# A change to a kernel

A Trainium2 kernel in raw Bass. Each change is traced through the code before it is run; then its result is given, and at the end why.

## The inputs

From the reference program:

~~~python
D_MODEL = 1024
BATCH = 1
SEQ = 1024
DEPTH = 1
A_HEADS = 4
A_QK_DIM = 64
A_WIDTH = A_HEADS * 2 * A_QK_DIM
Q_BLOCK = 128
N_BUCKETS = 32
MAX_DISTANCE = 128
B_HEADS = 4
B_HEAD_DIM = 64
B_WIDTH = B_HEADS * B_HEAD_DIM
B_DECAY_LORA = 64
B_AAA_LORA = 64
B_GATE_LORA = 128
B_LNX_EPS = 64e-5
C_GROUPS = 4
C_GROUP_DIM = 64
C_WIDTH = C_GROUPS * C_GROUP_DIM
CHUNK = 128
A_COLS = 3 * A_WIDTH
B_COLS = 3 * B_WIDTH + B_DECAY_LORA + B_AAA_LORA + B_GATE_LORA
C_COLS = 2 * C_WIDTH
IN_COLS = A_COLS + B_COLS + C_COLS
MIX_WIDTH = A_WIDTH + B_WIDTH + C_WIDTH
N_EXPERTS = 64
TOP_K = 8
N_GROUPS = 8
TOPK_GROUPS = 4
EXPERTS_PER_GROUP = N_EXPERTS // N_GROUPS
D_EXPERT = 256
D_SHARED = 256
ROUTED_SCALE = 2.5
EXPERT_BLOCK = 256
RMS_EPS = 1e-6
kernel_name = 'hybrid_diffattn_rwkv7_gmlp_moe_block'
~~~

The reference program's inputs, by name, type and shape:

~~~text
x: float32 [1, 1024, 1024]
c: float32 [1, 1024]
w_ada: float32 [1, 1024, 6144]
b_ada: float32 [1, 6144]
norm_pre_mix: float32 [1, 1024]
norm_post_mix: float32 [1, 1024]
norm_pre_ffn: float32 [1, 1024]
norm_post_ffn: float32 [1, 1024]
w_in: float32 [1, 1024, 3072]
w_out: float32 [1, 1024, 1024]
rel_bias_table: float32 [32, 4]
diff_lambda: float32 [1, 4, 64]
diff_subln: float32 [1, 128]
rwkv_mu: float32 [1, 1024]
rwkv_w0: float32 [1, 256]
rwkv_w2: float32 [1, 64, 256]
rwkv_a0: float32 [1, 256]
rwkv_a2: float32 [1, 64, 256]
rwkv_g2: float32 [1, 128, 256]
rwkv_k_k: float32 [1, 256]
rwkv_k_a: float32 [1, 256]
rwkv_r_k: float32 [1, 4, 64]
rwkv_lnx_g: float32 [1, 256]
rwkv_lnx_b: float32 [1, 256]
gmlp_ln_g: float32 [1, 256]
gmlp_ln_b: float32 [1, 256]
gmlp_w_s: float32 [1, 4, 128, 128]
gmlp_b_s: float32 [1, 4, 128]
router_w: float32 [1, 1024, 64]
router_bias: float32 [1, 64]
exp_w1: float32 [1, 64, 1024, 256]
exp_w3: float32 [1, 64, 1024, 256]
exp_w2: float32 [1, 64, 256, 1024]
shared_w1: float32 [1, 1024, 256]
shared_w3: float32 [1, 1024, 256]
shared_w2: float32 [1, 256, 1024]
~~~

## The kernel

This version passes the check below. Parts that the changes do not touch are left out, as marked.

~~~python
import concourse.bass as bass
from concourse import mybir
from contextlib import ExitStack
import math
import numpy as np
F32 = mybir.dt.float32
F32R = mybir.dt.float32r
ALU = mybir.AluOpType
ACT = mybir.ActivationFunctionType
AX = mybir.AxisListType
P = 128
D = 1024
S = 1024
NT = S // P
KC = D // P
BANK = 512
AH, AQK = 4, 64
# ... lines 18 to 22 left out
A_COLS, B_COLS = 3 * AW, 3 * BW + 64 + 64 + 128
# ... lines 24 to 31 left out
class Steps:
    def __init__(self, eng, sem):
        self.eng, self.sem, self.n = eng, sem, 0
# ... lines 35 to 38 left out
    def restart(self):
        self.eng.sem_inc(self.sem, 1)
        self.eng.sem_clear(self.sem)
        self.n = 0
def project(nc, io, dr, keep):
# ... lines 44 to 47 left out
    HALF = 2 * D
    GELU_AT = lambda t: 5 + 4 * t
    ADA_AT = [u for u in range(5, 6 * UNITS) if u % 5 in (0, 2, 4)][:2 * KC]
    with ExitStack() as ctx:
        sb = lambda n, s, dt=F32: ctx.enter_context(nc.sbuf_tensor(n, s, dt))
        spent = keep["spent"]
        def sem(n):
            spent.append(ctx.enter_context(nc.semaphore(n)))
            return spent[-1]
        hT = [sb(f"hT_{n}", [P, KC, S], F32R) for n in ("high", "low")]
        hT_at = (nc.sbuf_base + 31) // 32 * 32 - 2 * KC * S * 4
        w_at = hT_at + 2 * KC * S * 4
        w_raw = [sb(f"w_raw{j}", [P, KC, BANK]) for j in range(2)]
        w_high = [sb(f"w_in_high{j}", [P, KC, BANK], F32R) for j in range(2)]
        w_low = [nc.alloc_sbuf_tensor_at(f"w_in_low{j}", [P, KC, BANK], F32R, offset=w_at + j * KC * BANK * 4) for j in range(2)]
        acc = [sb(f"ada_sum{j}", [P, HALF]) for j in range(2)]
# ... lines 64 to 77 left out
        ada_first = [nc.alloc_sbuf_tensor_at(f"w_ada{n}", [P, HALF], F32, offset=hT_at + n * HALF * 4) for n in range(KC)]
# ... lines 79 to 83 left out
        table_b = nc.alloc_sbuf_tensor_at("table_b", [N_BUCKETS + 1, AH, P], F32, offset=BIAS_AT)
        oh = nc.alloc_sbuf_tensor_at("onehot", [N_BUCKETS + 1, 3 * P], F32, offset=flat_at)
        table = nc.alloc_sbuf_tensor_at("table", [N_BUCKETS + 1, AH], F32, offset=flat_at + 3 * P * 4)
        full = [acc[0][:, n * BANK:(n + 1) * BANK] for n in (2, 3, 0, 1)]
        h_bank = lambda b, k: bank[6 + k % 2] if b and k >= 4 else bank[4 + k % 4]
        bias_rows = acc[0][:, 0:AH * 3 * P].rearrange("p (h n) -> p h n", h=AH)
# ... lines 90 to 100 left out
        x_rstd, xn_ready, x_mm, hT_high, hT_low = sem("x_rstd"), [sem(f"xn_ready{b}") for b in range(2)], sem("x_mm"), sem("hT_high_done"), sem("hT_low_done")
# ... lines 102 to 116 left out
        def _(sp):
# ... lines 118 to 146 left out
            sp.wait_ge(x_mm, 2 * KC)
# ... lines 148 to 166 left out
            for h in range(AH):
                src = bass.AP(by_dist.tensor, h * P * 3 * P + P - 1, [[3 * P - 1, P], [1, 2 * P]])
# ... lines 169 to 175 left out
        def _(pool):
# ... lines 177 to 189 left out
            pool.wait_ge(x_mm, KC)
# ... lines 191 to 200 left out
        def _(act):
# ... lines 202 to 205 left out
            def split(g, i):
                act.wait_ge(w_in[g % 2][i], g // 2 * 16 + 16)
                act.copy(w_high[g % 2][:, pieces[i], :], w_raw[g % 2][:, pieces[i], :]).then_inc(high_done, 1)
            def x_squares(t):
                act.wait_ge(x_in[t], 16)
                step.then(act.activation(acc[1][:, 0:D], x[t], ACT.Square, accum_out=xs[:, 0, t:t + 1]))
# ... lines 212 to 223 left out
            for b in range(2):
                for k in range(KC):
                    if b == 0:
                        act.wait_ge(mod_ready, 1 + k // 4)
                    act.wait_ge(x_mm, b * KC + k + 1)
# ... lines 229 to 282 left out
        def _(dve):
# ... lines 284 to 297 left out
            def ada_add(part, k, src):
                a = acc[part % 2][:]
# ... lines 300 to 305 left out
            def ada_first_add(n, cs, k):
                a, src = acc[0][:, cs], ada_first[k][:, cs]
# ... lines 308 to 314 left out
            def low(g, i):
                dve.wait_ge(high_done, g * 4 + i + 1)
                tt(w_low[g % 2][:, pieces[i], :], w_raw[g % 2][:, pieces[i], :], w_high[g % 2][:, pieces[i], :], ALU.subtract).then_inc(low_done, 1)
# ... lines 318 to 434 left out
        def _(pe):
# ... lines 436 to 439 left out
            def first_column_sums(part, ps):
                for n in range((part.stop - part.start) // P):
                    at = part.start + n * P
                    q = mm(ps[:, n:n + 1], acc[0][:, at:at + P], one[:], start=True, stop=True)
                q.then_inc(ada_mm, 1)
            def column_sums(part, ps, at):
                pe.wait_ge(ada_sum, part * KC)
                for n in range(2 * KC):
                    q = mm(ps[:, at + n:at + n + 1], acc[part % 2][:, n * P:(n + 1) * P], one[:], start=True, stop=True)
                q.then_inc(ada_mm, 1)
            def transpose_x(b, k):
# ... lines 451 to 455 left out
                q.then_inc(x_mm, 1)
# ... lines 457 to 464 left out
            def unit_step(u, k):
                g, n = u // UNITS, u % UNITS
                w = (w_high[g % 2], w_low[g % 2])
# ... lines 468 to 507 left out
                t, at = divmod(u + 1 - GELU_AT(0), 4)
                if 1 <= t <= NT and at == 0:
                    if t == 1:
                        pe.wait_ge(wsT_done, 1)
                    pe.wait_ge(v_ready, t)
                    if t > 1:
                        pe.wait_ge(yc_ready, t - 1)
                    for c in range(CG):
                        q = mm(ps_s[:, c * CD:(c + 1) * CD], w_sT[:, c, :], z[:, t - 1, CW + c * CD:CW + (c + 1) * CD], start=True, stop=True)
                    q.then_inc(sv_mm, 1)
                if u == 3 * UNITS - 1:
                    column_sums(1, ps_m, 0)
                if u == 5 * UNITS - 1:
                    column_sums(2, ps_m, 2 * KC)
                if u == 5 * UNITS + 3:
                    pe.wait_ge(mod_ready, 3)
                    pe.transpose(ps_m[0:4 * KC, P:2 * P], mod[:], ident[:]).then_inc(mod_T, 1)
                if 5 * UNITS <= u < 5 * UNITS + AH:
                    h = u - 5 * UNITS
                    if h == 0:
                        pe.wait_ge(table_done, 2)
                        pe.wait_ge(yc_ready, NT)
                    else:
                        pe.wait_ge(bias_rows_ready, h)
                    mm(ps_s[:, 0:3 * P], table_b[:, h, :], oh[:], start=True, stop=True).then_inc(bias_mm, 1)
def load_exp_and_ln(nc, act):
    act.add_instruction(mybir.InstLoadActFuncSet(act_func_set_id=EXP_AND_LN, name=nc.get_next_instruction_name(),
                                                 engine=mybir.EngineType.Activation))
def attend(nc, io, dr, keep):
    with ExitStack() as ctx:
        sb = lambda n, s: ctx.enter_context(nc.sbuf_tensor(n, s, F32))
        cleared, keep["spent"] = keep["spent"], []
        spent = keep["spent"]
        def sem(n):
            spent.append(ctx.enter_context(nc.semaphore(n)))
            return spent[-1]
        ident, qT, kT, v, bias = keep["ident"], keep["qT"], keep["kT"], keep["v"], keep["bias"]
        lp, lam = sb("lambda_par", [P, 4, AQK]), sb("lambda", [P, 4])
        gain = sb("subln", [P, 2 * AQK])
        p = [[sb(f"p{b}{m}", [P, (S, S // 2)[b]]) for m in range(2)] for b in range(2)]
        attn = [sb(f"attn{b}", [P, (S, S // 2)[b]]) for b in range(2)]
        aT = [sb(f"attnT{b}", [P, (NT, NT // 2)[b], P]) for b in range(2)]
# ... lines 550 to 555 stand in the diff
        ps_t, ps_o = (ctx.enter_context(nc.psum_tensor(n, [P, BANK], F32)) for n in ("ps_attnT", "ps_o"))
        consts_in, lam_dot, lam_exp, dve_step, act_step = (sem(n) for n in (
            "att_consts_in", "lam_dot", "lam_exp", "att_dve_step", "att_act_step"))
# ... lines 559 to 564 stand in the diff
        N = len(ITEMS)
        halves = lambda n: [(a, min(a + 4, n + 1)) for a in range(0, n + 1, 4)]
        halves_to = lambda i: sum(len(halves(n)) for _, n in ITEMS[:i])
        block = ctx.enter_context(nc.Block())
        @block.gpsimd
        def _(pool):
            for s in cleared:
                pool.sem_clear(s)
        @block.sync
        def _(sp):
            sp.dma_start(lp[:], io["diff_lambda"].rearrange("l a b -> l (a b)").partition_broadcast(P)).then_inc(consts_in, 16)
            sp.dma_start(gain[:], io["diff_subln"][0:1, :].partition_broadcast(P)).then_inc(consts_in, 16)
# ... lines 577 to 588 stand in the diff
            step = Steps(act, act_step)
            def exponentials(i):
                L = (ITEMS[i][1] + 1) * P
                act.wait_ge(s_max, i + 1)
                if i >= 2:
                    act.wait_ge(a_ready, i - 1)
                for m in range(2):
                    q = act.activation(p[i % 2][m][:, 0:L], ps_s[i % 2][:, m, 0:L], ACT.Exp, bias=st[i % 4][:, m:m + 1],
                                       accum_out=st[i % 4][:, 2 + m:3 + m])
                q.then_inc(s_exp, 1)
            def copy_half(i, x):
                a, z = halves(ITEMS[i][1])[x]
                act.wait_ge(t_mm, halves_to(i) + x + 1)
                if i >= 2:
                    act.wait_ge(o_mm, i - 1)
                act.copy(aT[i % 2][:, a:z, :], ps_t[:, 0:(z - a) * P].rearrange("p (a n) -> p a n", n=P)).then_inc(t_read, 1)
            def stats(i):
                s = st[i % 4]
                act.wait_ge(o_mm, i + 1)
                act.activation(s[:, 5:6], s[:, 2:3], ACT.Square, scale=math.sqrt(RMS_EPS))
                step.then(act.activation(junk[:], ps_o[:, 0:P], ACT.Square, accum_out=s[:, 8:9]))
                step.then(act.activation(s[:, 9:10], s[:, 8:9], ACT.Ln, scale=1.0 / P, bias=s[:, 5:6]))
                act.activation(s[:, 10:11], s[:, 9:10], ACT.Exp, scale=-0.5).then_inc(o_rstd, 1)
            for r in range(N + 3):
                if 2 <= r < N + 2:
                    copy_half(r - 2, 0)
                if r >= 3:
                    stats(r - 3)
                if 2 <= r < N + 2 and ITEMS[r - 2][1] >= 4:
                    copy_half(r - 2, 1)
                if r < N:
                    exponentials(r)
                if r == 0:
                    act.wait_ge(lam_dot, 1)
                    act.activation(lam[:, 2:4], lam[:, 0:2], ACT.Exp).then_inc(lam_exp, 1)
        @block.vector
# ... lines 625 to 630 stand in the diff
                h, n = ITEMS[i]
                L = (n + 1) * P
                w = min(L, 2 * P)
                dve.wait_ge(s_mm, i + 1)
                if i >= 4:
                    dve.wait_ge(o_ready, i - 3)
                near = ps_s[i % 2][:, :, L - w:L]
                step.then(tt(near, near, bias[:, h, 2 * P - w:2 * P].unsqueeze(1).to_broadcast([P, 2, w]), ALU.add))
                dve.tensor_reduce(st[i % 4][:, 0:2], ps_s[i % 2][:, :, 0:L], AX.X, ALU.max, negate=True).then_inc(s_max, 1)
            def lambdas():
                dve.wait_ge(consts_in, 32)
                step.then(tt(lp[:, 0, :], lp[:, 0, :], lp[:, 1, :], ALU.mult))
                step.then(tt(lp[:, 2, :], lp[:, 2, :], lp[:, 3, :], ALU.mult))
                step.then(dve.tensor_reduce(lam[:, 0:1], lp[:, 0, :], AX.X, ALU.add))
                dve.tensor_reduce(lam[:, 1:2], lp[:, 2, :], AX.X, ALU.add).then_inc(lam_dot, 1)
                step.then(ts(gain[:], gain[:], 1.0 - LAMBDA_INIT, None, ALU.mult))
                dve.wait_ge(lam_exp, 1)
                step.then(tt(lam[:, 0:1], lam[:, 3:4], lam[:, 2:3], ALU.subtract))
                step.then(ts(lam[:, 0:1], lam[:, 0:1], -LAMBDA_INIT, None, ALU.add))
            def combine(i):
                L, s, a = (ITEMS[i][1] + 1) * P, st[i % 4], attn[i % 2]
                dve.wait_ge(s_exp, i + 1)
                if i >= 2:
                    dve.wait_ge(t_mm, halves_to(i - 1))
                step.then(dve.reciprocal(s[:, 4:5], s[:, 3:4]))
                step.then(stt(s[:, 4:5], s[:, 2:3], lam[:, 0:1], s[:, 4:5], ALU.mult, ALU.mult))
                stt(a[:, 0:L], p[i % 2][1][:, 0:L], s[:, 4:5], p[i % 2][0][:, 0:L], ALU.mult, ALU.add).then_inc(a_ready, 1)
            def normed(i):
                dve.wait_ge(o_rstd, i + 1)
                if i >= 2:
                    dve.wait_ge(o_out[i % 2], 16 * (i // 2))
                stt(o[i % 2][:], ps_o[:, 0:P], st[i % 4][:, 10:11], gain[:], ALU.mult, ALU.mult).then_inc(o_ready, 1)
            for r in range(N + 3):
                if r < N:
                    row_max(r)
                if r == 0:
                    lambdas()
                if r >= 3:
                    normed(r - 3)
                if 1 <= r <= N:
                    combine(r - 1)
        @block.tensor
# ... lines 673 to 712 left out
class Chunk:
    def __init__(self, sb, j):
# ... lines 715 to 725 left out
        self.ys, self.yq, self.yo = f("y", BW), f("y_sq", BW), f("y_out", BW)
# ... lines 727 to 737 left out
def rwkv(nc, io, dr, keep):
    HALF = math.exp(-0.5)
    with ExitStack() as ctx:
        sb = lambda n, s: ctx.enter_context(nc.sbuf_tensor(n, s, F32))
        cleared, keep["spent"] = keep["spent"], []
        spent = keep["spent"]
        def sem(n):
            spent.append(ctx.enter_context(nc.semaphore(n)))
            return spent[-1]
# ... lines 747 to 763 left out
        y_out = [sem(f"y_out{j}") for j in range(2)]
# ... lines 765 to 772 left out
        ta_mm, taT_ready, U_mm, U_ready, state_mm, state_ready, Y_mm, y_copy, y_var, y_rstd, y_ready = (sem(n) for n in (
            "ta_mm", "taT_ready", "U_mm", "U_ready", "state_mm", "state_ready", "Y_mm", "y_copy", "y_var", "y_rstd", "y_ready"))
# ... lines 775 to 791 left out
        at_mm = lambda c, k, e: (c * 7 + k) * 2 + e + 1
# ... lines 793 to 799 left out
        def _(sp):
            sp.wait_ge(keep["rwkv_in"], 16 * 14)
            sp.sem_inc(ready, 1)
            def store(c):
                sp.wait_ge(y_ready, c + 1)
                sp.dma_start(dr["ymix"][c * P:(c + 1) * P, AW:AW + BW], chunk[c % 2].yo[:]).then_inc(y_out[c % 2], 16)
# ... lines 806 to 808 left out
            for t in range(2):
                sp.wait_ge(y_out[t], 16)
# ... lines 811 to 814 left out
            for j in range(2):
                sp.wait_ge(y_out[j], 16 * NT // 2)
        @block.gpsimd
        def _(pool):
# ... lines 819 to 832 left out
            def bonus_value(c):
                w = chunk[c % 2]
                pool.wait_ge(bonus, c + 1)
                if c >= 2:
                    pool.wait_ge(y_ready, c - 1)
# ... lines 838 to 849 left out
        def _(act):
# ... lines 851 to 856 left out
            def copy_pow(c, k, e):
                dst = (pow2, pow4, pow8, None, pow2, pow4)[k]
                act.wait_ge(inv_mm, at_mm(c, k, e))
# ... lines 860 to 887 left out
            def copy_y(c):
                act.wait_ge(Y_mm, c + 1)
                if c >= 2:
                    act.wait_ge(y_ready, c - 1)
# ... lines 892 to 921 left out
            def copy_gate(c):
                act.wait_ge(lora_mm, c + 1)
                if c >= 6:
                    act.wait_ge(y_ready, c - 5)
# ... lines 926 to 989 left out
        def _(dve):
# ... lines 991 to 998 left out
            dve.sem_inc(state_ready, 1)
            dve.wait_ge(ready, 1)
            def add(c, k, e):
                w = chunk[c % 2]
                dst, src = (w.inv[:, heads(e), :], sums(e)) if k < 4 else (rhs_half(w, e), rhs_sums(e))
                dve.wait_ge(inv_mm, at_mm(c, k, e))
# ... lines 1005 to 1100 left out
            def y_final(c):
# ... lines 1102 to 1106 left out
                if c >= 2:
                    dve.wait_ge(y_out[c % 2], c // 2 * 16)
                tt(w.yo[:], w.ys[:], w.vb[:], ALU.add).then_inc(y_ready, 1)
# ... lines 1110 to 1385 left out
BLOCKS = E + (S * TOP_K - E) // P
# ... lines 1387 to 1391 left out
SLOTS_AT = 20640
XG_AT = [118944, 118944 + 4352, 165536, 165536 + 4352]
LISTS = S // P
# ... lines 1395 to 1412 left out
def norm_route_experts(nc, io, dr, keep, out):
    with ExitStack() as ctx:
        ends = {}
        def sb(n, s, dt=F32):
            made = ctx.enter_context(nc.sbuf_tensor(n, s, dt))
            ends[n] = nc.sbuf_base
            return made
        sem = lambda n: ctx.enter_context(nc.semaphore(n))
# ... lines 1421 to 1428 left out
        slot1_at = keep["parts_at"] + KC * D * 4
        post, scale, shift = (nc.alloc_sbuf_tensor_at(n, [P, D], F32, offset=slot1_at + j * D * 4) for j, n in enumerate(("post_scale", "scale2", "shift2")))
        e_bias = sb("router_bias", [P, E])
        ones, strict, before = sb("ones", [P, P]), sb("strict", [P, P]), sb("group_before", [P, NG, NG])
# ... lines 1433 to 1440 left out
        part = lambda n, s, offset: nc.alloc_sbuf_tensor_at(n, s, F32R, offset=offset)
        row_at = lambda n: ends[n] - D * 4
        w_out_s = [part("w_out_high", [P, KC, D], keep["parts_at"]), part("w_out_low", [P, KC, D], W_OUT_AT)]
# ... lines 1444 to 1448 left out
        cnt, more, nblk, end, ind, nbc = sb("counts", [E, 1]), sb("more", [E, 8]), sb("n_blocks", [E, 1]), sb("end", [E, 1]), sb("ended", [E, NB]), sb("nbc", [E, P])
# ... lines 1450 to 1452 left out
        consts_in, weights_in, zero_done, zero_out, dve_step, act_step = (sem(n) for n in (
            "r_consts_in", "r_weights_in", "r_zero_done", "r_zero_out", "r_dve_step", "r_act_step"))
        x_in, x2_out, h2_out = ([sem(f"{n}{j}") for j in range(2)] for n in ("r_x_in", "x2_out", "h2_out"))
        ym_in, acc_out, idx, idx_ready = keep["ym_in"], keep["acc_out"], keep["idx"], keep["idx_ready"]
        yT_high, yT_low, wo_high, wo_low, ws_high, ws_low, h2T_cast, h2T_low = (sem(n) for n in (
            "r_yT_high", "r_yT_low", "r_wo_high", "r_wo_low", "r_ws_high", "r_ws_low", "r_h2T_high", "r_h2T_low"))
        half_mm, yT_mm, proj_mm, up_mm, hT_mm, pos_mm, route_mm, aT_mm, down_mm = (sem(n) for n in (
# ... lines 1460 to 1481 left out
        def _(sp):
# ... lines 1483 to 1499 left out
            sp.wait_ge(zero_done, 1)
            sp.dma_start(dr["h2"][S:S + P, 0:D], lane[0].ysh[:]).then_inc(zero_out, 16)
            sp.dma_start(dr["h2"][S:S + P, D:], lane[0].ysh[:, 0:E]).then_inc(zero_out, 16)
            sp.dma_start(dr["acc"][S:S + P, :], lane[0].ysh[:]).then_inc(zero_out, 16)
            sp.dma_start(dr["lists"], io["c_lists"]).then_inc(lists_in, 16)
            for r in range(-1, NT + 2):
# ... lines 1506 to 1527 left out
                if r >= 2:
                    t = r - 2
                    sp.wait_ge(ysh_done, 2 * t + 2)
                    sp.dma_start(dr["acc"][rows(t), :], lane[t % 2].ysh[:]).then_inc(acc_out[t % 2], 16)
            for landed in (*x2_out, *h2_out):
                sp.wait_ge(landed, nth(NT))
            sp.wait_ge(zero_out, 48)
# ... lines 1535 to 1538 left out
        def _(pool):
# ... lines 1540 to 1544 left out
            for t in range(NT):
                w = lane[t % 2]
                pool.wait_ge(pos_done, t + 1)
                for n in range(TOP_K):
                    pool.indirect_dma_start(flat, bass.IndirectOffsetOnAxis(ap=w.dest[:, n:n + 1], axis=0), ids[:, t:t + 1], None).then_inc(lists_out[t % 2], 16)
# ... lines 1550 to 1554 left out
            pool.indirect_dma_start(list_rows[:], None, dr["lists"], bass.IndirectOffsetOnAxis(ap=row[:], axis=0)).then_inc(rows_in, 16)
# ... lines 1556 to 1561 left out
            for n in range(4):
                pool.wait_ge(idx_ready, n + 1)
                pool.indirect_dma_start(keep["xg"][n][:], None, dr["h2"], bass.IndirectOffsetOnAxis(ap=idx[n][:, 1:2], axis=0),
                                         bounds_check=S - 1, oob_is_err=False).then_inc(xg_in[n], 16)
            stage["gpsimd"](pool)
        @block.scalar
        def _(act):
# ... lines 1569 to 1593 left out
            def h_copy(t):
                w = lane[t % 2]
                act.wait_ge(hT_mm, t + 1)
                if t >= 2:
                    act.wait_ge(up_mm, t - 1)
# ... lines 1599 to 1613 left out
            def shared_out(t):
                w = lane[t % 2]
                if t == 0:
                    act.wait_ge(zero_out, 48)
# ... lines 1618 to 1622 left out
            def split_first():
                act.wait_ge(w13_in[0], 64)
                for which, k in PIECES:
                    act.copy(stage["w13_s"][0][0][:, which, k], stage["w13"][:, 0, which, k]).then_inc(stage["w_high"], 1)
# ... lines 1627 to 1672 left out
        def _(dve):
            step = Steps(dve, dve_step)
            tt, ts, stt = dve.tensor_tensor, dve.tensor_scalar, dve.scalar_tensor_tensor
            dve.memset(lane[0].ysh[:], 0.0).then_inc(zero_done, 1)
# ... lines 1677 to 1713 left out
            def shared_arg(t):
                w = lane[t % 2]
                dve.wait_ge(up_mm, t + 1)
# ... lines 1717 to 1802 left out
            def first_rows():
                dve.wait_ge(rows_T, 1)
                step.then(dve.tensor_copy(lists[:, 0:P], ps_c[:, 0:P]))
                for j in range(1, 4):
                    dve.tensor_copy(idx[j][:, 1:2], lists[:, j:j + 1]).then_inc(idx_ready, 1)
            def first_row():
                dve.wait_ge(first_in, 16)
                dve.tensor_copy(idx[0][:, 1:2], first[:]).then_inc(idx_ready, 1)
            def split_first(pieces):
                for n in pieces:
                    which, k = PIECES[n]
                    dve.wait_ge(stage["w_high"], n + 1)
                    tt(stage["w13_s"][0][1][:, which, k], stage["w13"][:, 0, which, k], stage["w13_s"][0][0][:, which, k],
                       ALU.subtract).then_inc(stage["w_low"], 1)
# ... lines 1817 to 1893 left out
        def _(pe):
# ... lines 1895 to 1938 left out
            def up(t, steps):
# ... lines 1940 to 1952 left out
                if steps[-1] == KC - 1:
                    q.then_inc(up_mm, 1)
# ... lines 1955 to 2034 left out
            mm(ps_b[:, 2 * E + 1:2 * E + 2], ind[:, 0:P], nblk[:], start=True, stop=True)
            mm(ps_a[:, NB:2 * NB], slot_step[:], ind[:], start=True, stop=True).then_inc(sched_mm, 1)
            transpose_act(NT - 2)
            down(NT - 2)
            transpose_act(NT - 1)
            down(NT - 1)
            pe.wait_ge(rows_in, 16)
            pe.transpose(ps_c[:, 0:P], list_rows[:], ident[:]).then_inc(rows_T, 1)
            stage["tensor"](pe)
def experts(nc, io, dr, keep, out, ctx):
    DE = D + E
    sem = lambda n: ctx.enter_context(nc.semaphore(n))
    ident, tab, lists, tab_done, x2_out = keep["ident"], keep["tab"], keep["list_ids"], keep["tab_done"], keep["x2_out"]
    raw = keep["w_experts"]
    w13 = raw[:, :, 0:2 * KC * F].rearrange("p s (a k f) -> p s a k f", a=2, k=KC)
    w2 = raw[:, :, 2 * KC * F:].rearrange("p s (k d) -> p s k d", k=FC)
    def at(n, s, offset, dt=F32):
        return nc.alloc_sbuf_tensor_at(n, s, dt, offset=offset)
    idx, xg, acc_out = keep["idx"], keep["xg"], keep["acc_out"]
    row = DE * 4
    xg01, xg23 = XG_AT[0], XG_AT[2]
    w2_s = [keep["w2_high"], at("w2_low", [P, FC, D], xg01 + 2 * row, F32R)]
    sg = at("act", [P, F], xg01 + 2 * row + 4 * BANK * 4)
    y1_at = xg01 + 2 * row + 4 * BANK * 4 + F * 4
    half1 = y1_at + 2 * D * 4
    small = xg23 + 2 * row + 5 * D * 4
    w13_at = W_OUT_AT - P * 4
    xT = [at("xT_high", [P, KC, P], y1_at + D * 4, F32R), at("xT_low", [P, KC, P], small - D * 4, F32R)]
    w13_s = [[at(f"w13_{n}0", [P, 2, KC, F], w13_at + j * 4 * D * 4, F32R) for j, n in enumerate(("high", "low"))],
             [at("w13_high1", [P, 2, KC, F], half1, F32R), at("w13_low1", [P, 2, KC, F], xg23 + 2 * row, F32R)]]
    y = [at("y_rows0", [P, D], half1 + 4 * D * 4), at("y_rows1", [P, D], y1_at)]
    assert half1 + 5 * D * 4 <= xg23
    aT_s = [at("actT_high", [P, FC, P], w13_at + 8 * D * 4, F32R), keep["actT_low"]]
    wslot = [at(f"slot_w{j}", [P, 1], small + j * 32) for j in range(4)]
    assert small + 4 * 32 <= w13_at and w13_at + 8 * D * 4 + FC * P * 4 < 224 * 1024
    banks = keep["rbank"]
    k8 = lambda x: x.rearrange("p b (k n) -> p (b k) n", k=KC // 2)
    ps_x, ps_y, ps_h = banks[:, 0:2, :], banks[:, 2:4, :], banks[:, 4, :]
    ps_a = banks[:, 5, 0:FC * P].rearrange("p (k n) -> p k n", k=FC)
    list_turns = lists[:, 0:NB // 4 * 4].rearrange("p (n c) -> p c n", c=4)
    held = sem("held")
    w13_in, w2_in = keep["w13_in"], keep["w2_in"]
    w13_ready, w2_ready = sem("w13_ready"), sem("w2_ready")
# ... lines 2078 to 2093 stand in the diff
        return eng.value_load(tab[0:1, ENDS + E - 1:ENDS + E], min_val=E, max_val=BLOCKS)
    def expert_of(eng, n):
        return eng.value_load(tab[0:1, bass.ds(n, 1)], min_val=0, max_val=E - 1)
    def slot_of(eng, n):
        return eng.value_load(tab[0:1, bass.ds(n + NB, 1)], min_val=0, max_val=SLOTS - 1)
    def sync(sp):
        def load(e, s, turn, after):
            if after is not None:
                sp.wait_ge(w_low, sp.value_load(tab[0:1, bass.ds(after + ENDS4, 1)], min_val=4, max_val=4 * BLOCKS))
            if after is not None or s >= PREFETCHED:
                load_up(sp, io, keep, e, s)
            if after is not None or s:
                before = (s - 1) % SLOTS
                sp.wait_ge(w2_in[before], turn * 32 + (32 if s else 0))
                sp.sem_inc(w2_ready, 1)
            if after is not None:
                sp.wait_ge(d_low, sp.value_load(tab[0:1, bass.ds(after + ENDS, 1)], min_val=1, max_val=BLOCKS))
            if after is not None or s >= PREFETCHED:
                load_down(sp, io, keep, e, s)
            sp.wait_ge(w13_in[s], turn * 64 + 64)
            sp.sem_inc(w13_ready, 1)
        for s in range(SLOTS):
            load(s, s, 0, None)
        sp.wait_ge(tab_done, 1)
        with sp.Fori(1, E // SLOTS) as i:
            for s in range(SLOTS):
                load(i * SLOTS + s, s, i, i * SLOTS + s - SLOTS)
        sp.wait_ge(w2_in[SLOTS - 1], E // SLOTS * 32)
        sp.sem_inc(w2_ready, 1)
        for half in range(2):
            sp.wait_ge(w_low, sp.value_load(tab[0:1, ENDS4 + E - SLOTS + 1 + half:ENDS4 + E - SLOTS + 2 + half], min_val=4, max_val=4 * BLOCKS))
            for t in range(4 * half, 4 * half + 4):
# ... lines 2126 to 2134 stand in the diff
        sp.wait_ge(outs, 16 * NT)
# ... lines 2136 to 2142 stand in the diff
            pool.indirect_dma_start(xg[j][:], None, dr["h2"], bass.IndirectOffsetOnAxis(ap=idx[j][:, 1:2], axis=0),
                                     bounds_check=S - 1, oob_is_err=False).then_inc(xg_in[j], 16)
        for j in range(2):
            pool.wait_ge(acc_out[j], 8 * NT)
        with pool.Fori(0, TURNS) as i:
            with pool.If(nb > i * 4):
                for j in range(4):
                    b = i * 4 + j
# ... lines 2151 to 2163 stand in the diff
        def x_copy(n, j):
            act.wait_ge(x_mm, n + 1)
            act.copy(xT[0][:], k8(ps_x)).then_inc(x_copied, 1)
            act.copy(wslot[j][:], xg[j][:, bass.ds(expert_of(act, n) + D, 1)]).then_inc(xw_ready, 1)
        def split(n, par, which):
            e, w = expert_of(act, n), slot_of(act, n)
            act.wait_ge(w13_ready, e + 1)
            for a in which:
                act.copy(w13_s[par][0][:, a], w13[:, bass.ds(w, 1), a].squeeze(1)).then_inc(w_high, 2)
        def down_operands(n):
            act.wait_ge(at_mm, n + 1)
            act.copy(aT_s[0][:], ps_a).then_inc(aT_high, 1)
            e, w = expert_of(act, n), slot_of(act, n)
            act.wait_ge(w2_ready, e + 1)
            act.wait_ge(dn_mm, n + 1)
            act.copy(w2_s[0][:], w2[:, bass.ds(w, 1)].squeeze(1)).then_inc(d_high, 1)
        def silu(n):
            act.wait_ge(up_mm, n + 1)
            act.activation(sg[:], ps_h[:, 0:F], ACT.Silu).then_inc(silu_done, 1)
        def y_copy(n, j):
            act.wait_ge(y_free, n + 3)
            act.wait_ge(dn_mm, n + 2)
            act.copy(y[j % 2][:].rearrange("p (b n) -> p b n", b=2), ps_y).then_inc(y_ready, 1)
        x_copy(0, 0)
        act.wait_ge(x2_out[1], 8 * NT)
        split(1, 1, range(2))
        act.wait_ge(acc_out[0], 8 * NT)
        silu(0)
        x_copy(1, 1)
        split(2, 0, range(1))
        act.wait_ge(acc_out[1], 8 * NT)
        with act.Fori(0, TURNS) as i:
            with act.If(nb > i * 4):
                for j in range(4):
                    b = i * 4 + j
                    down_operands(b)
                    y_copy(b - 1, (j + 3) % 4)
                    split(b + 2, j % 2, range(1, 2))
                    act.wait_ge(act_ready, b + 1)
                    silu(b + 1)
                    x_copy(b + 2, (j + 2) % 4)
                    split(b + 3, (j + 1) % 2, range(1))
        y_copy((nb + 3) // 4 * 4 - 1, 3)
        load_exp_and_ln(nc, act)
# ... lines 2208 to 2214 stand in the diff
    def vector(dve):
        dve.wait_ge(tab_done, 1)
        nb = n_blocks(dve)
        def indices(i, j):
            dve.wait_ge(y_free, i * 4 + j + 1)
            dve.tensor_copy(idx[j][:], list_turns[:, j, bass.ds(i, 2)]).then_inc(idx_ready, 1)
        def split_rest(n, par, which):
            w = slot_of(dve, n)
            for a in which:
                dve.wait_ge(w_high, n * 4 + 2 * a + 2)
                dve.tensor_tensor(w13_s[par][1][:, a], w13[:, bass.ds(w, 1), a].squeeze(1), w13_s[par][0][:, a],
                                  ALU.subtract).then_inc(w_low, 2)
        def act_rest(n):
            dve.wait_ge(aT_high, n + 1)
            dve.tensor_tensor(aT_s[1][:], ps_a, aT_s[0][:], ALU.subtract).then_inc(aT_ready, 1)
        def down_rest(n):
            w = slot_of(dve, n)
            dve.wait_ge(d_high, n + 1)
            dve.tensor_tensor(w2_s[1][:], w2[:, bass.ds(w, 1)].squeeze(1), w2_s[0][:], ALU.subtract).then_inc(d_low, 1)
        def x_rest(n):
            dve.wait_ge(x_copied, n + 1)
            dve.tensor_tensor(xT[1][:], k8(ps_x), xT[0][:], ALU.subtract).then_inc(x_low, 1)
        def activate(n, j):
            dve.wait_ge(silu_done, n + 1)
            dve.wait_ge(xw_ready, n + 1)
            dve.scalar_tensor_tensor(sg[:], sg[:], wslot[j][:], ps_h[:, F:2 * F], ALU.mult, ALU.mult).then_inc(act_ready, 1)
        x_rest(0)
        split_rest(1, 1, range(2))
        activate(0, 0)
        x_rest(1)
        with dve.Fori(0, TURNS) as i:
            with dve.If(nb > i * 4):
                for j in range(4):
                    b = i * 4 + j
                    split_rest(b + 2, j % 2, range(1))
                    act_rest(b)
                    indices(i, j)
                    down_rest(b)
                    split_rest(b + 2, j % 2, range(1, 2))
                    activate(b + 1, (j + 1) % 4)
                    x_rest(b + 2)
        dve.wait_ge(y_ready, (nb + 3) // 4 * 4 + 1)
# ... lines 2257 to 2262 stand in the diff
            if t + 1 < NT:
                times_post(t + 1)
            dve.wait_ge(keep["x2_in"][t // 4], 64)
            dve.wait_ge(posted, t + 1)
            dve.wait_ge(f_rstd, t + 1)
            dve.scalar_tensor_tensor(x2[t], acc_post[t][:], f_st[:, t, 2:3], x2[t], ALU.mult, ALU.add).then_inc(sums, 1)
    def tensor(pe):
        pe.wait_ge(tab_done, 1)
        nb = n_blocks(pe)
        pe.sem_inc(dn_mm, 1)
        def x_transpose(n, j, turn):
            pe.wait_ge(xg_in[j], turn * 16 + 16)
            for k in range(KC):
                q = pe.transpose(ps_x[:, k // 4, (k % 4) * P:(k % 4 + 1) * P], xg[j][:, 0:D].rearrange("p (c k) -> p k c", k=KC)[:, k, :], ident[:])
            q.then_inc(x_mm, 1)
        def up(n, par):
            pe.wait_ge(x_copied, n + 1)
            pe.wait_ge(w_high, n * 4 + 4)
            up_pass(n, par, 0, 0)
            pe.wait_ge(w_low, n * 4 + 4)
            up_pass(n, par, 0, 1)
            pe.wait_ge(x_low, n + 1)
            up_pass(n, par, 1, 0).then_inc(up_mm, 1)
        def up_pass(n, par, a, z):
            for k in range(KC):
                q = pe.matmul(ps_h.rearrange("p (a n) -> p a n", a=2), xT[a][:, k, :], w13_s[par][z][:, :, k, :],
                              start=(k + a + z == 0), stop=(k == KC - 1 and a == 1))
            return q
        def down(n):
            pe.wait_ge(y_ready, n + 1)
            pe.wait_ge(d_high, n + 1)
            down_pass(0, 0)
            pe.wait_ge(aT_ready, n + 1)
            down_pass(1, 0)
            pe.wait_ge(d_low, n + 1)
            down_pass(0, 1).then_inc(dn_mm, 1)
        def down_pass(a, z):
            for half in range(2):
                for k in range(FC):
                    q = pe.matmul(ps_y[:, half, :], aT_s[a][:, k, :], w2_s[z][:, k, half * BANK:(half + 1) * BANK],
                                  start=(k + a + z == 0), stop=(k == FC - 1 and z == 1))
            return q
# ... lines 2305 to 2308 left out
        with pe.Fori(0, TURNS) as i:
            with pe.If(nb > i * 4):
                for j in range(4):
                    b = i * 4 + j
                    pe.wait_ge(act_ready, b + 1)
                    for k in range(FC):
                        q = pe.transpose(ps_a[:, k, :], sg[:].rearrange("p (c k) -> p k c", k=FC)[:, k, :], ident[:])
                    q.then_inc(at_mm, 1)
# ... lines 2317 to 2319 left out
    return {"sync": sync, "gpsimd": gpsimd, "scalar": scalar, "vector": vector, "tensor": tensor,
            "w13_s": w13_s, "w13": w13, "w_high": w_high, "w_low": w_low}
def load_up(eng, io, keep, e, s):
    w13 = keep["w_experts"][:, s, 0:2 * KC * F].rearrange("p (a k f) -> p a k f", a=2, k=KC)
    for which, name in enumerate(("exp_w1", "exp_w3")):
        view = io[name][0].rearrange("e (p k) f -> e p k f", p=P)[bass.ds(e, 1)].squeeze(0)
# ... lines 2326 to 2328 left out
def load_down(eng, io, keep, e, s):
    w2 = keep["w_experts"][:, s, 2 * KC * F:].rearrange("p (k d) -> p k d", k=FC)
    view = io["exp_w2"][0].rearrange("e (p k) d -> e p k d", p=P)[bass.ds(e, 1)].squeeze(0)
# ... lines 2332 to 2338 left out
def constants():
# ... lines 2340 to 2349 left out
    return {
# ... lines 2351 to 2359 left out
        "c_thresholds": f(np.broadcast_to([-1] + [P * n for n in range(1, S // P)], (E, 8))),
# ... lines 2361 to 2365 left out
        "c_empty": f(S + np.arange(P)[:, None]),
        "c_lists": f(np.broadcast_to(S + np.arange(P)[None, :], (E * LISTS + 1, P))),
        "c_list_at": f(np.arange(E)[None, :] * S + 1),
        "c_halves": f(-math.exp(-0.5) * np.concatenate([s < SUB, s >= SUB], 1)),
    }
def build(nc, io, out, dr):
    with ExitStack() as ctx:
        sb = lambda n, s: ctx.enter_context(nc.sbuf_tensor(n, s, F32))
        w2_high = ctx.enter_context(nc.sbuf_tensor("w2_high", [P, FC, D], F32R))
        keep = {"spent": [], "w2_high": w2_high, "ident": sb("ident", [P, P])}
# ... lines 2376 to 2378 left out
        with ExitStack() as qkv:
            for n, s in (("qT", [P, AH, S]), ("kT", [P, AH, S]), ("v", [P, NT, AW])):
                keep[n] = qkv.enter_context(nc.sbuf_tensor(n, s, F32))
            keep["bias"] = nc.alloc_sbuf_tensor_at("bias", [P, AH, 2 * P], F32, offset=BIAS_AT)
# ... lines 2383 to 2385 left out
            for n, s in (("wa0", [P, 2 * BW]), ("k_k", [P, BW]), ("k_a", [P, BW]), ("r_k", [P, BW]), ("lnx_g", [P, BW]),
                         ("lnx_b", [P, BW]), ("wa2", [P, 2 * BW]), ("g2", [P, BW]), ("mask4", [P, 4, SUB]), ("masks", [P, 4, SUB]), ("cum_m", [P, P]),
                         ("halves_m", [P, 2])):
                keep["rwkv"][n] = nc.alloc_sbuf_tensor_at(n, s, F32, offset=at)
                at += 4 * math.prod(s[1:])
            keep["mixed"] = [nc.alloc_sbuf_tensor_at(f"p_mixed{j}", [P, B_COLS], F32, offset=MIXED_AT + j * B_COLS * 4) for j in range(NT)]
# ... lines 2392 to 2396 left out
        keep["actT_low"] = nc.alloc_sbuf_tensor_at("actT_low", [P, FC, second_half], F32R, offset=keep["upper_at"])[:, :, 0:P]
        keep["tab"] = ctx.enter_context(nc.sbuf_tensor("tab", [1, 2 * NB + 2 * E], mybir.dt.int32))
        keep["ym_in"] = [ctx.enter_context(nc.semaphore(f"ymix_in{j}")) for j in range(2)]
        keep["ymix_first"] = [nc.alloc_sbuf_tensor_at(f"ymix_first{j}", [P, D], F32, offset=YMIX_AT + j * D * 4) for j in range(2)]
        keep["idx_ready"] = ctx.enter_context(nc.semaphore("idx_ready"))
        keep["idx"] = [ctx.enter_context(nc.sbuf_tensor(f"idx{j}", [P, 2], mybir.dt.int32)) for j in range(4)]
        keep["xg_in"], keep["acc_out"] = ([ctx.enter_context(nc.semaphore(f"{n}{j}")) for j in range(m)] for n, m in (("xg_in", 4), ("acc_out", 2)))
        keep["xg"] = [nc.alloc_sbuf_tensor_at(f"gathered{j}", [P, D + E], F32, offset=XG_AT[j]) for j in range(4)]
        for n in ("w13_in", "w2_in"):
            keep[n] = [ctx.enter_context(nc.semaphore(f"{n}{s}")) for s in range(SLOTS)]
        keep["w_out"] = nc.alloc_sbuf_tensor_at("w_out", [P, KC, D], F32, offset=W_OUT_AT)
        rwkv(nc, io, dr, keep)
        keep["post_in"], keep["x2_in"] = ctx.enter_context(nc.semaphore("post_in")), [ctx.enter_context(nc.semaphore(f"x2_kept_in{n}")) for n in range(2)]
        slots_at = (nc.sbuf_base + 31) // 32 * 32
        assert slots_at <= SLOTS_AT
        free_at, slots_at = slots_at, SLOTS_AT
        keep["w_experts"] = nc.alloc_sbuf_tensor_at("w_experts", [P, SLOTS, 3 * KC * F], F32, offset=slots_at)
        keep["parts_at"] = slots_at
        assert slots_at + SLOTS * 3 * KC * F * 4 <= XG_AT[0]
        keep["post2"] = nc.alloc_sbuf_tensor_at("post2", [P, D], F32, offset=slots_at + (3 * KC + 2 * KC) * F * 4)
        keep["x2"] = [nc.alloc_sbuf_tensor_at(f"x2_kept{half}", [P, 4, D], F32, offset=slots_at + (1 + half) * 3 * KC * F * 4) for half in range(2)]
        keep["acc_at"] = [slots_at + n * D * 4 for n in (0, 1, 2, 3, 4, 5, 11, 16, 17)]
        with nc.sbuf_tensor("w_prefetched", [P, (SLOTS_AT - free_at) // 4 + PREFETCHED * 3 * KC * F], F32):
            norm_route_experts(nc, io, dr, keep, out)
DUMP = ["rows", "mixed", "ymix", "x2", "h2", "acc", "out_x"]
_INS = ['x', 'c', 'w_ada', 'b_ada', 'norm_pre_mix', 'norm_post_mix', 'norm_pre_ffn', 'norm_post_ffn',
        'w_in', 'w_out', 'rel_bias_table', 'diff_lambda', 'diff_subln', 'rwkv_mu', 'rwkv_w0', 'rwkv_w2', 'rwkv_a0', 'rwkv_a2',
        'rwkv_g2', 'rwkv_k_k', 'rwkv_k_a', 'rwkv_r_k', 'rwkv_lnx_g', 'rwkv_lnx_b', 'gmlp_ln_g', 'gmlp_ln_b', 'gmlp_w_s', 'gmlp_b_s',
        'router_w', 'router_bias', 'exp_w1', 'exp_w3', 'exp_w2', 'shared_w1', 'shared_w3', 'shared_w2']
def kernel(**inputs):
    import concourse.bacc as bacc
    from concourse.bass_utils import run_bass_kernel_spmd
    nc = bacc.Bacc("TRN2", target_bir_lowering=False, num_devices=1, dynamic_dma_scratch_size=8192)
    arrays, io = {}, {}
    for name, a in [(n, np.ascontiguousarray(inputs[n])) for n in _INS] + list(constants().items()):
        arrays[f"in_{name}"] = a
        io[name] = nc.dram_tensor(f"in_{name}", a.shape, mybir.dt.from_np(a.dtype), kind="ExternalInput").ap()
    out = nc.dram_tensor("out_x", (1, S, D), F32, kind="ExternalOutput").ap()
    dr = {
        "rows": nc.dram_tensor("rows", (1, 6 * D), F32).ap(),
        "mixed": nc.dram_tensor("mixed", (S, B_COLS), F32).ap(),
        "bias_by_dist": nc.dram_tensor("bias_by_dist", (AH, P, 3 * P), F32).ap(),
        "x2": nc.dram_tensor("x2", (S, D), F32).ap(),
# ... lines 2440 to 2445 stand in the diff
    r = run_bass_kernel_spmd(nc, [arrays], core_ids=[0])
    return r.results[0]["out_x"]
~~~

## The check

Each version is built for the chip and then run in the instruction-level simulator with its race detector on. The run must end, and the outputs must be finite and agree with the reference within bounds. A version can fail by a data race, a semaphore race, a deadlock, NaN or inf, wrong values, a read of memory that it has not written, or a refusal by the build. The simulator fills memory that was never written with NaN and refuses most reads of bytes that still belong to an earlier tile.

## Change 1, to the kernel above

~~~diff
--- before.py
+++ after.py
@@ -550,6 +550,7 @@
         o = [sb(f"o{b}", [P, P]) for b in range(2)]
         junk = sb("squares", [P, P])
         st = [sb(f"soft_stats{b}", [P, 12]) for b in range(4)]
+        zero = sb("zero_rows", [P, D])
         ps_long = ctx.enter_context(nc.psum_tensor("ps_long", [P, 2, S], F32))
         ps_short = ctx.enter_context(nc.psum_tensor("ps_short", [P, 2, S // 2], F32))
         ps_s = (ps_long, ps_short)
@@ -559,6 +560,7 @@
         s_mm, s_max, s_exp, a_ready, t_mm, t_read, o_mm, o_rstd, o_ready = (sem(n) for n in (
             "scores_mm", "scores_max", "scores_exp", "attn_ready", "attnT_mm", "attnT_copied", "o_mm", "o_rstd", "o_ready"))
         o_out, mixed_in = [sem(f"o_out{b}") for b in range(2)], sem("mixed_in")
+        zero_done, zero_out = sem("att_zero_done"), sem("att_zero_out")
         mixed = keep["mixed"]
         assert nc.sbuf_base <= MIXED_AT
         ITEMS = [(h, n) for h in range(AH) for a in range(NT // 2) for n in (NT - 1 - a, a)]
@@ -577,12 +579,16 @@
             rwkv_constants(nc, io, dr, keep, sp)
             for c in range(NT):
                 sp.dma_start(mixed[c][:], dr["mixed"][c * P:(c + 1) * P, :]).then_inc(mixed_in, 16)
+            sp.wait_ge(zero_done, 1)
+            for t in range(NT):
+                sp.dma_start(dr["acc1"][t * P:(t + 1) * P, :], zero[:]).then_inc(zero_out, 16)
             for i, (h, n) in enumerate(ITEMS):
                 sp.wait_ge(o_ready, i + 1)
                 sp.dma_start(dr["ymix"][n * P:(n + 1) * P, h * P:(h + 1) * P], o[i % 2][:]).then_inc(o_out[i % 2], 16)
             for b in range(2):
                 sp.wait_ge(o_out[b], 16 * (N // 2))
             sp.wait_ge(mixed_in, 16 * NT)
+            sp.wait_ge(zero_out, 16 * NT)
         @block.scalar
         def _(act):
             load_exp_and_ln(nc, act)
@@ -625,6 +631,7 @@
         def _(dve):
             step = Steps(dve, dve_step)
             tt, ts, stt = dve.tensor_tensor, dve.tensor_scalar, dve.scalar_tensor_tensor
+            dve.memset(zero[:], 0.0).then_inc(zero_done, 1)
             dve.memset(keep["rwkv"]["wa2"][64:128, BW:], 0.0)
             dve.memset(keep["rwkv"]["wa2"][0:64, 0:BW], 0.0)
             def row_max(i):
@@ -2078,16 +2085,21 @@
     w_high, w_low, x_low = sem("w_high"), sem("w_low"), sem("x_low")
     aT_high, d_high, d_low = sem("aT_high"), sem("d_high"), sem("d_low")
     xg_in, idx_ready = keep["xg_in"], keep["idx_ready"]
-    x_mm, x_copied, xw_ready, up_mm, silu_done, act_ready, at_mm, aT_ready, dn_mm, y_ready, y_out, y_free = (
+    x_mm, x_copied, xw_ready, up_mm, silu_done, act_ready, at_mm, aT_ready, dn_mm, y_ready, y_free = (
         sem(n) for n in ("x_mm", "x_copied", "xw_ready", "up_mm", "silu_done", "act_ready",
-                         "at_mm", "aT_ready", "dn_mm", "y_ready", "e_y_out", "e_y_free"))
+                         "at_mm", "aT_ready", "dn_mm", "y_ready", "e_y_free"))
+    y_out, sums_of = [sem(f"e_y_out{j}") for j in range(2)], [dr["acc"], dr["acc1"]]
     TURNS = (BLOCKS + 3) // 4
+    slots_at = keep["parts_at"]
     post, x2 = keep["post2"], [keep["x2"][t // 4][:, t % 4, :] for t in range(NT)]
     acc_tile = [nc.alloc_sbuf_tensor_at(f"acc_tile{t}", [P, D], F32, offset=keep["acc_at"][t]) for t in range(NT)]
     acc_post = [nc.alloc_sbuf_tensor_at(f"acc_post{t}", [P, D], F32, offset=W_OUT_AT + t * D * 4) for t in range(NT)]
     squares = [nc.alloc_sbuf_tensor_at(f"acc_squares{n}", [P, D], F32, offset=half1 + n * D * 4) for n in range(2)]
+    acc1_at = [slots_at + n * D * 4 for n in (18, 19, 20, 21, 22, 23)] + [half1 + n * D * 4 for n in (2, 3)]
+    acc1_tile = [nc.alloc_sbuf_tensor_at(f"acc1_tile{t}", [P, D], F32, offset=acc1_at[t]) for t in range(NT)]
     f_st = nc.alloc_sbuf_tensor_at("f_stats", [P, NT, 3], F32, offset=keep["acc_at"][NT])
-    f_step, acc_in = sem("f_act_step"), [sem(f"acc_in{t}") for t in range(NT)]
+    f_step, acc_in, acc1_in = sem("f_act_step"), [sem(f"acc_in{t}") for t in range(NT)], [sem(f"acc1_in{t}") for t in range(NT)]
+    f_added, f_held = sem("f_added"), sem("f_held")
     f_rstd, posted, sums, outs = sem("f_rstd"), sem("f_posted"), sem("f_sums"), sem("f_out")
     ENDS, ENDS4 = 2 * NB, 2 * NB + E
     def n_blocks(eng):
@@ -2126,9 +2138,19 @@
                 sp.dma_start(keep["x2"][half][:, t % 4, :], dr["x2"][t * P:(t + 1) * P, :]).then_inc(keep["x2_in"][half], 16)
         sp.wait_ge(d_low, sp.value_load(tab[0:1, ENDS + E - SLOTS + 1:ENDS + E - SLOTS + 2], min_val=1, max_val=BLOCKS))
         sp.dma_start(keep["post2"][:], dr["rows"][:, 5 * D:6 * D].partition_broadcast(P)).then_inc(keep["post_in"], 16)
-        sp.wait_ge(y_out, n_blocks(sp) * 16)
+        nb = n_blocks(sp)
+        sp.wait_ge(y_out[1], nb // 2 * 16)
         for t in range(NT):
-            sp.dma_start(acc_tile[t][:], dr["acc"][t * P:(t + 1) * P, :]).then_inc(acc_in[t], 16)
+            sp.dma_start(acc_tile[t][:], dr["acc1"][t * P:(t + 1) * P, :]).then_inc(acc_in[t], 16)
+        sp.wait_ge(y_out[0], (nb + 1) // 2 * 16)
+        sp.sem_inc(f_held, 1)
+        sp.wait_ge(w_high, (nb + 3) // 4 * 16 + 10)
+        sp.sem_inc(f_held, 1)
+        sp.wait_ge(w_low, (nb + 3) // 4 * 16 + 8)
+        sp.sem_inc(f_held, 1)
+        sp.wait_ge(dn_mm, (nb + 3) // 4 * 4 + 1)
+        for t in range(NT):
+            sp.dma_start(acc1_tile[t][:], dr["acc"][t * P:(t + 1) * P, :]).then_inc(acc1_in[t], 16)
         for t in range(NT):
             sp.wait_ge(sums, t + 1)
             sp.dma_start(out[0][t * P:(t + 1) * P, :], x2[t]).then_inc(outs, 16)
@@ -2136,7 +2158,7 @@
     def gpsimd(pool):
         pool.wait_ge(tab_done, 1)
         nb = n_blocks(pool)
-        pool.sem_inc(y_free, 3)
+        pool.sem_inc(y_free, 2)
         def gather(n, j):
             pool.wait_ge(idx_ready, n + 1)
             pool.sem_inc(held, 1)
@@ -2151,13 +2173,14 @@
                     pool.wait_ge(x_mm, b + 1)
                     pool.wait_ge(xw_ready, b + 1)
                     gather(b + 4, j)
+                    pool.wait_ge(y_out[j % 2], (i * 2 + j // 2) * 16)
+                    pool.sem_inc(y_free, 1)
                     pool.wait_ge(y_ready, b + 2)
                     pool.sem_inc(held, 1)
-                    pool.wait_ge(y_out, b * 16)
-                    pool.sem_inc(y_free, 1)
-                    pool.indirect_dma_start(dr["acc"], bass.IndirectOffsetOnAxis(ap=idx[j][:, 0:1], axis=0), y[j % 2][:], None,
-                                            bounds_check=S - 1, oob_is_err=False, compute_op=ALU.add).then_inc(y_out, 16)
-        pool.wait_ge(y_out, (nb + 3) // 4 * 64)
+                    pool.indirect_dma_start(sums_of[j % 2], bass.IndirectOffsetOnAxis(ap=idx[j][:, 0:1], axis=0), y[j % 2][:], None,
+                                            bounds_check=S - 1, oob_is_err=False, compute_op=ALU.add).then_inc(y_out[j % 2], 16)
+        for j in range(2):
+            pool.wait_ge(y_out[j], (nb + 3) // 4 * 32)
     def scalar(act):
         act.wait_ge(tab_done, 1)
         nb = n_blocks(act)
@@ -2208,7 +2231,7 @@
         f_after = Steps(act, f_step)
         act.wait_ge(w_low, (nb + 3) // 4 * 16 + 8)
         for t in range(NT):
-            act.wait_ge(acc_in[t], 16)
+            act.wait_ge(f_added, t + 1)
             f_after.then(act.activation(squares[t % 2][:], acc_tile[t][:], ACT.Square, accum_out=f_st[:, t, 0:1]))
             f_after.then(act.activation(f_st[:, t, 1:2], f_st[:, t, 0:1], ACT.Ln, scale=1.0 / D, bias=keep["eps"][:, 0:1]))
             act.activation(f_st[:, t, 2:3], f_st[:, t, 1:2], ACT.Exp, scale=-0.5).then_inc(f_rstd, 1)
@@ -2257,6 +2280,9 @@
         dve.wait_ge(keep["post_in"], 16)
         def times_post(t):
             dve.wait_ge(acc_in[t], 16)
+            dve.wait_ge(acc1_in[t], 16)
+            dve.tensor_tensor(acc_tile[t][:], acc_tile[t][:], acc1_tile[t][:], ALU.add).then_inc(f_added, 1)
+            dve.wait_ge(f_added, t + 1)
             dve.tensor_tensor(acc_post[t][:], acc_tile[t][:], post[:], ALU.mult).then_inc(posted, 1)
         times_post(0)
         for t in range(NT):
@@ -2440,6 +2466,7 @@
         "h2": nc.dram_tensor("h2", (S + P, D + E), F32).ap(),
         "lists": nc.dram_tensor("lists", (E * LISTS + 1, P), F32).ap(),
         "acc": nc.dram_tensor("acc", (S + P, D), F32).ap(),
+        "acc1": nc.dram_tensor("acc1", (S + P, D), F32).ap(),
         "ymix": nc.dram_tensor("ymix", (S, D), F32).ap(),
     }
     build(nc, io, out, dr)
~~~

### Trace

1. The diff, hunk by hunk.
- `attend`: new SBUF tile `zero` [P, D] (4096 bytes per partition) and new semaphores `zero_done` and `zero_out`.
- `attend` sync: after the `mixed` loads, a wait for `zero_done`, eight stores of `zero` into `dr["acc1"]`, and a closing wait `16 * NT`.
- `attend` vector: a memset of `zero` comes first.
- `experts` setup: `y_out` becomes two semaphores and `sums_of` names two DRAM sums. Added are `acc1_tile`, `acc1_in`, `f_added` and `f_held`.
- `experts` sync tail: `acc_tile` is loaded from `acc1` after the odd scatters, and `acc1_tile` from `acc` after several further waits.
- `experts` gpsimd: `y_free` starts at 2, and its increment moves before the `y_ready` wait. Scatters alternate between sums and semaphores.
- `experts` scalar waits `f_added`; vector adds the two sums in place.
- `kernel`: DRAM tensor `acc1`, (S+P, D).

2. Zeroing. `dve.memset(zero[:], 0.0).then_inc(zero_done, 1)` is the first vector instruction and depends on nothing, so SP's wait ends. The eight stores cover rows 0 to 1023. They share one semaphore, but the only wait is for the full 128, which needs every increment. Does anything touch rows 1024 and up? The scatter has `bounds_check=S - 1` and the loads read rows below S, so no unwritten row is read. The stores have landed before SP leaves the block, long before the first scatter.

3. Space in `attend`. Printed tiles: `w2_high` 8192, `ident` 512, `qT`+`kT`+`v` 49152, `lp` 1024, `gain` 512, `p` 12288, `attn` 6144, `aT` 6144, `o` 1024, `squares` 512, and now 4096. That is near 90 KB, far under 224 KiB. The values of `MIXED_AT`, `BIAS_AT` and the start of the rwkv constants are left out, so the assert and any overlap with fixed-address constants cannot be checked here.

4. Do the parity counts match? Block b = 4i + j. Earlier scatters of its parity number b // 2 = 2i + j // 2, and the pool waits `(i * 2 + j // 2) * 16`. b=0: 0. b=1: 0. b=2: 16. b=7: i=1, j=3, giving 48 for blocks 1, 3, 5. Each scatter therefore starts after the previous one on its sum has landed. The Trainium skill's DMA page warns that an accumulating DMA beside another access of the same bytes loses writes. Here the two in flight use different DRAM tensors.

5. Is `y` overwritten while a scatter reads it? At block b the pool brings `y_free` to 2 + b + 1 = b+3. `y_copy(n)` waits for n+3, hence for pool block n, whose wait shows scatter n-2 landed. `y_copy(2)` waits 5, given at block 2 after `y_out[0]` reached 16, and `y[0]` is free. `y_copy(-1)` waits 2, the initial value. The last, `y_copy(4T-1)` with T turns run, waits 4T+2, and block 4T-1 gives exactly 4T+2.

6. Is `idx[j]` overwritten too early? `indices` for block b waits for b+1, which comes from pool block b-2. That block waited for scatters of its parity through b-4, the last reader of column 0 of `idx[j]`. Column 1 was read by gather b. Vector has passed `x_rest(b)`, which follows `x_copied`, `x_mm` and `xg_in[j]`, so that gather has landed.

7. Can the moved increment deadlock? `y_copy(b)` now needs pool block b past `gather(b + 4)`, hence `idx_ready` b+5 from vector `indices` of block b. That needs `y_free` b+1 (pool block b-2) and `act_rest(b)`, which follows ACT's `down_operands(b)`. ACT issues `down_operands(b)` before `y_copy(b)`. `x_copy(b)`, for `xw_ready`, was two blocks earlier. For b=0: `idx_ready` 5 needs `y_free` 1, already 2. The pool then waits `y_ready` 2 from `y_copy(0)`, which its own preceding increment to 3 released. No cycle appears. PE lines 2305 to 2319 are partly left out.

8. SP's early load. There are `nb // 2` odd blocks below nb, so `nb // 2 * 16` is right. For odd nb this no longer waits for block nb-1; may `acc_tile` still overwrite weights? A slot is 24576 bytes, six units of 4096. `(118944 - 20640) / 24576` is 4, fitting four slots. Tiles lie at units 0 to 5 (slot 0), 11 (slot 1) and 16 (slot 2). The threshold -1 gives every expert at least one block, so block nb-1 is expert 63, in slot 3. All blocks of expert 62 are at most nb-2. Scatter nb-2 landed, so `y_copy(nb-2)` saw `dn_mm` at nb, and `down(nb-2)` had waited for `d_low` nb-1. Reads of slot 2's `w2` are over. For even nb the wait includes block nb-1. The padding blocks' slot entries are made in lines left out; the former code equally loaded these units before the padding blocks ended.

9. The second load. `y_out[0]` waits `(nb + 1) // 2 * 16`, the number of even blocks. Padding scatters carry ids from S upward, which the bound drops. `acc1_tile` occupies units 18 to 23, all slot 3, and `half1` units 2 and 3, inside `w13_high1`. Who reads slot 3 last? The padding and lookahead splits may.
- `w_high`: 4 from the first pieces, 4 for block 1, 2 for block 2, then 16 per turn: 16T + 10, as waited.
- `w_low`: 4 + 4 + 16T = 16T + 8, as waited.
- `dn_mm`: 1 + 4T, as waited; each `down` follows `d_high` and `d_low`, which end the `w2` reads.

10. Is `w13_high1` free? Its last writes are for block 4T+1, its last vector read is in the final `w_low`. Its last PE reader is `up(4T-1)`, whose `up_mm` precedes `silu(4T-1)` and `act_ready`, on which the transpose before `down(4T-1)` waits. `squares` uses units 0 and 1, and `y_rows0` starts at unit 4: no overlap.

11. Final arithmetic. Vector waits for `acc_in[t]` and `acc1_in[t]`, adds in place, then waits `f_added` t+1 before reading, so the same-engine dependency has its semaphore. ACT waits for the same count before squaring. Both operands are fp32 in SBUF at partition 0, which is legal. Nothing later writes `acc_tile`. SP's added waits depend on no tail instruction of vector or ACT that itself waits for SP's tail loads, so `times_post(0)` is reached.

12. Closing waits. Each turn issues two scatters per parity, 32 counts each, matching `(nb + 3) // 4 * 32`. The two sums together hold shared output plus every routed block; only fp32 addition order changes.

13. Weighing. The riskiest new access is the `acc1_tile` load over slot 3 and `w13_high1`, closed by the waits for `w_high` 16T+10, `w_low` 16T+8 and `dn_mm` 4T+1. What remains unseen is the placement of `zero_rows` beside fixed-address constants, and semaphore supply. No fault follows from the printed lines; the forecast is a pass.

Verdict before the run: it passes the check (chance of passing: 83 in 100).

### Result

The version passed the check. It also gave the right result on a Trainium2 chip.

## Why change 1 passed

A near version failed with a data race:

~~~text
RaceCondition: Single-core race (core 0)
WRITE(acc1_tile0_8031) without proper synchronization with prior op READ(w_experts_7984) which is Activation instruction #1626, but this WRITE is only synchronized with Activation instructions through #1622. The current op is SDMA packets on HWDGE queue of SP (qSPDynamicHW) engines 0,1,2,3,4,5,6,7,8,9,10,11,12,13,14,15 (#630 on engine 0).
Prior Instruction I-9898 : ACT TensorCopy out=[dt.float32r@w13_high0_8002_set:[[4096, 128], [1, 2048]]] in=[dt.float32@w_experts_7984_set:R[Activation_tmp_9903][[24576, 128], [1, 2048]]]  update:S[w_high]+=2
[cut]
~~~

From that version to this one:

~~~diff
--- before.py
+++ after.py
@@ -2100,5 +2100,5 @@
     f_st = nc.alloc_sbuf_tensor_at("f_stats", [P, NT, 3], F32, offset=keep["acc_at"][NT])
     f_step, acc_in, acc1_in = sem("f_act_step"), [sem(f"acc_in{t}") for t in range(NT)], [sem(f"acc1_in{t}") for t in range(NT)]
-    f_added = sem("f_added")
+    f_added, f_held = sem("f_added"), sem("f_held")
     f_rstd, posted, sums, outs = sem("f_rstd"), sem("f_posted"), sem("f_sums"), sem("f_out")
     ENDS, ENDS4 = 2 * NB, 2 * NB + E
@@ -2144,5 +2144,9 @@
             sp.dma_start(acc_tile[t][:], dr["acc1"][t * P:(t + 1) * P, :]).then_inc(acc_in[t], 16)
         sp.wait_ge(y_out[0], (nb + 1) // 2 * 16)
+        sp.sem_inc(f_held, 1)
+        sp.wait_ge(w_high, (nb + 3) // 4 * 16 + 10)
+        sp.sem_inc(f_held, 1)
         sp.wait_ge(w_low, (nb + 3) // 4 * 16 + 8)
+        sp.sem_inc(f_held, 1)
         sp.wait_ge(dn_mm, (nb + 3) // 4 * 4 + 1)
         for t in range(NT):
~~~

The riskiest access is the late load of `acc1_tile`. Its units 18 to 23 overlay weight slot 3. ACT runs ahead of the blocks it finishes: with T turns run, its last trip, b = 4T-1, ends in `split(b + 3, (j + 1) % 2, range(1))`. That copies the first half of block 4T+2's weights from the slot into `w13_high0`.

Vector has no matching `split_rest` for 4T+2. Its last is for 4T+1, so `w_low` ends at 4 × (4T+2) = 16T+8 and proves nothing about this copy. `dn_mm` at 4T+1 does not cover it either. `w_high` totals 4 + 4 + 2 + 16T = 16T+10, and its last 2 are this copy's. The line `sp.wait_ge(w_high, (nb + 3) // 4 * 16 + 10)` therefore orders the load behind it.

The near version lacked that line. Its message names a WRITE of `acc1_tile0` against an ACT TensorCopy from `w_experts` into `w13_high0` with `w_high`+=2, #1626, synchronized only through #1622. After the split of 4T+1 come a silu, two copies and this split, four instructions, which fits; the turn is likely the last, since the message prints none. The deciding rule comes from the code and the message: a DMA overwriting the source of an engine's reads, with no drain or barrier between, needs a wait that covers the last of them. The three `f_held` increments also differ, but order no reader.

The trace in hindsight. The forecast was right. Step 9 decided it: it recounted `w_high` as 16T+10 and named "padding and lookahead splits" as the late readers of slot 3. It did not single out block 4T+2's copy, nor say that `w_low` at 16T+8 stops one split short of it. Step 3 rested on left-out addresses, step 7 on a partly left-out PE loop, and step 8 on left-out slot entries of padding blocks. The pass settles for the tested inputs that `zero_rows` fits beside the fixed-address constants, that enough semaphores exist, that no cycle stops the run, and that the early `acc_tile` load raises no race. The chip run gave the right result as well.

To carry over. When a tail DMA is laid over a buffer that a pipelined loop reads ahead, find each engine's very last read, including lookahead for blocks never finished, and check that a waited count covers that read. A count from a later stage may stop one block short.
